# A change to a kernel

A Trainium2 kernel in raw Bass. Each change is traced through the code before it is run; then its result is given, and at the end why.

## The inputs

From the reference program:

~~~python
D_MODEL = 1024
BATCH = 1
SEQ = 256
DEPTH = 2
CHUNK = 64
N_MIXERS = 4
N_A = len(range(0, DEPTH, N_MIXERS))
N_B = len(range(1, DEPTH, N_MIXERS))
N_C = len(range(2, DEPTH, N_MIXERS))
N_D = len(range(3, DEPTH, N_MIXERS))
EPS = 1e-6
Q_BLOCK = 128
MLA_HEADS = 16
MLA_NOPE = 64
MLA_ROPE = 32
MLA_QK = MLA_NOPE + MLA_ROPE
MLA_V = 64
MLA_Q_RANK = 384
MLA_KV_RANK = 256
ROPE_BASE = 10000.0
ML_HEADS = 4
ML_QK = D_MODEL // 8
ML_V = D_MODEL // 4
GATE_CAP = 15.0
GLA_HEADS = 4
GLA_K = D_MODEL // 8
GLA_V = D_MODEL // 4
GLA_GATE_RANK = 16
GLA_TAU = 16.0
CONV_WIDTH = 31
D_FF = 4 * D_MODEL
N_A_LAYERS = DEPTH // 2
N_B_LAYERS = DEPTH - N_A_LAYERS
D_FF_2 = 2816
CONV_WIDTH_2 = 3
N_HEADS = 16
N_KV_GROUPS = 4
HEADS_PER_GROUP = N_HEADS // N_KV_GROUPS
HEAD_DIM = D_MODEL // N_HEADS
N_BRANCH = 3
CMP_BLOCK = 32
CMP_STRIDE = 16
CMP_HIDDEN = 2 * HEAD_DIM
SLC_BLOCK = 64
N_SELECT = 16
WINDOW = 512
N_BUCKETS = 32
MAX_EXACT = N_BUCKETS // 2
MAX_DISTANCE = 4096
NEG = -1e30
def setup_inputs(seed=0):
    out = dict(first_inputs(seed))
    for name, value in second_inputs(seed + 1).items():
        if name != "x":
            out[name + "_2"] = value
    return out
def setup_inputs(seed=0):
    import zlib
    import numpy as np
    out = dict(_drawn_inputs(seed))
    spreads = {}
    factors = {'norm_mix': 2.83,
     'mla_q_norm': 8.0,
     'mla_kv_norm': 8.0,
     'mla_q_gain': 8.0,
     'mla_k_gain': 8.0,
     'mlstm_head_norm': 6.938,
     'ffn1_norm_2': 8.0,
     'mix_norm_2': 3.63,
     'ffn2_norm_2': 21.486,
     'attn_q_norm_2': 27.336,
     'kv_norm_2': 26.603,
     'k_norm_2': 23.448,
     'cmp_pe_k_2': 106.845,
     'cmp_pe_v_2': 199.555,
     'rel_bias_2': 29.062}
    for name, (base, spread) in spreads.items():
        noise = np.random.default_rng([zlib.crc32(name.encode()), seed]).standard_normal(out[name].shape)
        drawn = base * np.exp(spread * noise) if base else spread * noise
        out[name] = __import__('jax').numpy.asarray(drawn.astype(out[name].dtype))
    for name, factor in factors.items():
        out[name] = (out[name] * factor).astype(out[name].dtype)
    return out
~~~

## The kernel

This version passes the check below. Parts that the changes do not touch are left out, as marked.

~~~python
from contextlib import ExitStack
import numpy as np
import concourse.bass as bass
from concourse import mybir
F32 = mybir.dt.float32
F32R = mybir.dt.float32r
ACT = mybir.ActivationFunctionType
ALU = mybir.AluOpType
AX_X = mybir.AxisListType.X
P = 128
S = 256
TB = S // P
D = 1024
KD = D // P
BLK = 8
TILE = BLK * P
RING = 4
BANK = 512
# ... lines 19 to 21 left out
H, NOPE, ROPE, VD = 16, 64, 32, 64
# ... lines 23 to 28 left out
FF2 = 2816 // P
# ... lines 30 to 44 left out
TILE0, OUT0 = {}, {}
N_TILES = N_OUTS = 0
for _name, _tiles, _outs in STAGES:
    TILE0[_name], OUT0[_name] = N_TILES, N_OUTS
    N_TILES, N_OUTS = N_TILES + _tiles, N_OUTS + _outs
VEC = {}
# ... lines 51 to 55 left out
    VEC[_name] = N_VEC
# ... lines 57 to 92 left out
    for tb in range(TB):
# ... lines 94 to 96 left out
def build(nc, x_in, tiles, vecs, rows, consts, rel_bias, w1c_k, w1c_v, w2c_k, w2c_v, y_out):
    ctx = ExitStack()
    with ctx:
# ... lines 100 to 107 left out
        with nc.sbuf_tensor("w1c_all", [P, 2 * 16 * P], F32) as w1c_all:
# ... lines 109 to 124 left out
        with nc.sbuf_tensor("os", [P, KD * 2 * S], F32R) as os_:
# ... lines 126 to 133 left out
        with nc.sbuf_tensor("hs", [P, FF1 * 2 * S], F32R) as hs:
# ... lines 135 to 138 left out
        psum = ctx.enter_context(nc.psum_tensor("psum", [P, 8 * BANK], F32))
# ... lines 140 to 147 left out
        hi_ready, lo_ready = sem("hi_ready"), sem("lo_ready")
        tile_done = sem("tile_done")
        out_read = sem("out_read")
# ... lines 151 to 157 left out
        xhi_ready, xs_ready = sem("xhi_ready"), sem("xs_ready")
        hid_ready, hhi_ready, hs_ready = sem("hid_ready"), sem("hhi_ready"), sem("hs_ready")
# ... lines 160 to 169 left out
        a_pT, a_pTs, a_pv, a_o = (sem(f"a_{n}") for n in ("pT", "pTs", "pv", "o"))
        o_turn = {n: sem(f"turn_{n}") for n in ("o_a", "o_m", "o_n")}
        m_gates, m_tanh, m_rows, m_at, m_cols, m_floor, m_bcd, m_st, m_logw, m_exp, m_ptd = (
            sem(f"m_{n}") for n in ("gates", "tanh", "rows", "at", "cols", "floor", "bcd", "st", "logw", "exp", "ptd"))
        m_one_, m_num, m_hd, m_sqd, m_stdd, m_sig, m_gated = (sem(f"m_{n}") for n in ("one", "num", "hd", "sqd", "stdd", "sig", "gated"))
# ... lines 175 to 181 left out
        n_q, n_s, n_log, n_max, n_exp, n_pT, n_pTd, n_pv, n_od = (
            sem(f"n_{n}") for n in ("q", "s", "log", "max", "exp", "pT", "pTd", "pv", "od"))
        half0, hid0, sil0, n_half, n_hid, n_sil = {}, {}, {}, 0, 0, 0
        for name, _, outs in STAGES:
# ... lines 186 to 191 left out
        RES = [n for n, _, _ in STAGES if n.split("_")[0] in ("wo", "down", "out", "cout")]
# ... lines 193 to 207 left out
        o_tok = part(0, TB * H * VD)
# ... lines 209 to 212 left out
        HEAD_SQ = [(k_tok[:, tb * 1024:(tb + 1) * 1024], NOPE, 2 * H + tb * H) for tb in range(TB)] + [(kr_tok, ROPE, 4 * H)]
# ... lines 214 to 256 left out
        m_h = part(9856, TB * D)
# ... lines 258 to 272 left out
        no_tok = part(2048, TB * D)
# ... lines 274 to 297 left out
        XS0, n_xs = {}, 0
# ... lines 299 to 310 left out
        def _(sp):
# ... lines 312 to 319 left out
            with sp.Fori(1, N_TILES // RING) as i:
                for s in range(RING):
                    sp.wait_ge(lo_ready, i * RING + (s + 1 - RING))
                    sp.dma_start(raw[s][:, :], tiles[bass.ds(i * RING + s, 1)].rearrange("o p n -> p (o n)")).then_inc(tile_loaded[s], 16)
            for t in range(N_TILES // RING * RING, N_TILES):
                s = t % RING
                sp.wait_ge(lo_ready, t + 1 - RING)
                sp.dma_start(raw[s][:, :], tiles[t]).then_inc(tile_loaded[s], 16)
            for k in range(KD):
                sp.wait_ge(out_read, OUT0["out_3"] + k + 1)
# ... lines 330 to 333 left out
        def _(pool):
# ... lines 335 to 339 left out
            def take_lo(s, t):
                pool.wait_ge(hi_ready, t + 1)
                pool.tensor_tensor(w_lo[s][:, :], raw[s][:, :], w_hi[s][:, :].bitcast(F32), ALU.subtract).then_inc(lo_ready, 1)
# ... lines 343 to 364 left out
            pool.wait_ge(out_read, OUT0["uq"] + 6)
# ... lines 366 to 379 left out
            tiles_between(before + RING, TILE0["wo_n"] + RING)
# ... lines 381 to 392 left out
        def _(act):
            def split(t, q=0):
# ... lines 395 to 398 left out
                if t >= RING:
                    act.wait_ge(tile_done, q * RING + (t + 1 - RING))
                act.activation(w_hi[s][:, :], raw[s][:, :], ACT.Copy).then_inc(hi_ready, 1)
            def take_half(name, b, o, t, q=0, p=slice(None)):
                act.wait_ge(tile_done, t + 1)
                if not (isinstance(o, int) and OUT0[name] + o < 4):
                    act.wait_ge(out_read, o + (OUT0[name] - 3))
# ... lines 406 to 414 left out
            def split_x(dst, src, gain):
                act.activation(dst, src, ACT.Copy, scale=gain).then_inc(xhi_ready, 1)
# ... lines 417 to 424 left out
            def residual(name, per, outs=KD):
                t0, o0 = TILE0[name], OUT0[name]
                last = name == RES[-1]
                gain = 0 if last else VEC[NEXT[name]]
                def four(i):
                    for u in range(4):
                        for j in range(per):
                            split(t0 + u * per + j + RING, i * per)
                        if not last:
                            act.wait_ge(out_read, i * 4 + (o0 + u + 1))
# ... lines 435 to 442 left out
            def up(name):
                t0, o0 = TILE0[name], OUT0[name]
                with act.Fori(0, FF1 // 4) as i:
                    for u in range(4):
                        take_half(name, (o0 + u) % 4, i * 4 + u, i * 4 + (t0 + u))
                        split(t0 + u + RING, i)
                        act.wait_ge(hid_ready, i * 4 + (hid0[name] + u + 1))
                        act.activation(at(hs, i * (8 * S) + u * 2 * S, S), fsum[(o0 + u) % 4][:, :], ACT.Copy).then_inc(hhi_ready, 1)
            def glu(name, between=None):
                t0, o0 = TILE0[name], OUT0[name]
                between = between or {}
                def four(i):
                    for u in range(4):
                        take_half(name, (o0 + u) % 4, i * 4 + u, i * 4 + (t0 + u))
                        split(t0 + u + RING, i)
                        if u % 2 == 0:
                            act.wait_ge(scaled, i * 4 + (half0[name] + u + 1))
                            act.activation(sil[u // 2][:, :], fsum[(o0 + u) % 4][:, :], ACT.Silu).then_inc(sil_ready, 1)
                        else:
                            act.wait_ge(hid_ready, i * 2 + (hid0[name] + u // 2 + 1))
# ... lines 463 to 471 left out
            def conv():
                name = "cin"
                t0, o0 = TILE0[name], OUT0[name]
                with act.Fori(0, KD // 4) as i:
                    for u in range(12):
                        take_half(name, (o0 + u) % 4, i * 12 + u, i * 12 + (t0 + u))
                        split(t0 + u + RING, i * 3)
                        if u % 3 == 2:
                            m = u // 3
                            act.wait_ge(hid_ready, i * 4 + (hid0[name] + m + 1))
                            act.activation(at(hs, i * (8 * S) + m * 2 * S, S), conv_y[m % 2], ACT.Copy).then_inc(hhi_ready, 1)
            def mla():
# ... lines 484 to 495 left out
                def squares(n):
                    src = HEAD_SQ[n][0]
                    if n >= 3:
                        act.wait_ge(head_sum, n - 2)
                    act.activation(mscr[n % 3][:, 0:src.shape[-1]], src, ACT.Square).then_inc(head_sq, 1)
                split(tq)
                act.wait_ge(out_read, OUT0["uk"] + 4)
# ... lines 503 to 508 left out
                act.wait_ge(out_read, OUT0["uq"] + 4)
# ... lines 510 to 513 left out
                act.wait_ge(out_read, OUT0["uq"] + 6)
# ... lines 515 to 521 left out
                def exps(i, u):
                    act.wait_ge(a_max, i * 4 + (u + 1))
                    for tb, (a, z) in enumerate([(0, P), (P, 3 * P)]):
                        act.activation(prob[u % 2][:, a:z], bank(2 + u % 2, a, z), ACT.Exp, scale=at(rstd, i * 4 + (tb * H + u), 1),
                                       bias=nmx[u][:, tb:tb + 1], accum_out=rsum[u][:, tb:tb + 1]).then_inc(a_exp, 1)
# ... lines 527 to 542 left out
            def out_hi(name, chunks=range(KD), gain=None):
                for k in chunks:
                    act.wait_ge(o_turn[name], k + 1)
                    act.activation(hi_part(os_, k), bank(5 + k % 3, 0, S), ACT.Copy,
                                   scale=1.0 if gain is None else vec[:, gain + k:gain + k + 1]).then_inc(xhi_ready, 1)
            def mlstm():
# ... lines 549 to 562 left out
                def exps(h):
                    act.wait_ge(m_logw, h + 1)
                    act.activation(m_w[h], m_w[h], ACT.Exp).then_inc(m_exp, 1)
                def squares(h):
                    act.wait_ge(m_hd, h + 1)
                    for tb in range(TB):
                        n = len(squares.done)
                        if n:
                            act.wait_ge(m_sqd, n)
                        act.activation(m_sq, m_h[:, tb * D + h * MV:tb * D + (h + 1) * MV], ACT.Square,
                                       accum_out=m_ss[:, tb * MH + h:tb * MH + h + 1]).then_inc(m_sqd, 1)
                        squares.done.append((h, tb))
                squares.done = []
                def gates(g):
                    for tb in range(TB):
                        o = OUT0["mo"] + 2 * g + tb
                        act.wait_ge(tile_done, TILE0["mo"] + 4 * g + 4)
                        act.wait_ge(out_read, o)
                        act.activation(m_o[:, tb * D + g * 512:tb * D + (g + 1) * 512], bank(o % 4), ACT.Sigmoid,
                                       scale=rstd[:, tb:tb + 1]).then_inc(out_read, 1)
                def roots():
# ... lines 584 to 599 stand in the diff
                for k in range(KD):
                    split_x(hi_part(os_, k), x[:, k * S:(k + 1) * S], vec[:, VEC["pre_1"] + k:VEC["pre_1"] + k + 1])
                act.wait_ge(out_read, OUT0["kv"] + 4)
                for tb in range(TB):
# ... lines 604 to 622 left out
            def nsa():
                t0 = TILE0["nq"]
                root("mid_1")
                used("ngate", 1)
                act.wait_ge(out_read, OUT0["ngate"] + 2)
                act.activation(n_gate, n_gate, ACT.Sigmoid).then_inc(n_sig, 1)
                used("nq", 4)
                def squares(g):
                    act.wait_ge(out_read, OUT0["nq"] + 2 * g + 2)
                    if g:
                        act.wait_ge(n_sum, 2)
                    for tb in range(TB):
                        act.activation(n_sq[:, tb * 512:(tb + 1) * 512], nq_tok[:, tb * D + g * 512:tb * D + (g + 1) * 512],
                                       ACT.Square).then_inc(n_sqd, 1)
                def roots(g):
# ... lines 638 to 640 left out
                def queries_turned(g):
                    act.wait_ge(n_turn, g + 1)
                    for b in range(2):
                        act.activation(n_qTa[:, (2 * g + b) * 512:(2 * g + b + 1) * 512], bank(4 + b), ACT.Copy).then_inc(n_qTd, 1)
# ... lines 645 to 663 left out
                def exps(i, w):
                    act.wait_ge(n_max, i * 4 + (w + 1))
                    for br in range(2):
                        for tb, (a, z) in enumerate([(0, P), (P, 3 * P)]):
                            m = 2 * tb + br
                            act.activation(n_p[w % 2][:, br * 384 + a:br * 384 + z], n_l[w % 2][:, br * 384 + a:br * 384 + z], ACT.Exp,
                                           bias=n_nmx[w][:, m:m + 1], accum_out=n_rs[w][:, m:m + 1]).then_inc(n_exp, 1)
# ... lines 671 to 676 left out
                squares(0)
                split(t0 + 4 + RING)
                roots(0)
                queries_turned(0)
                split(t0 + 5 + RING)
                queries(0, 0)
                queries(0, 1)
                compressed_exps(0)
                split(t0 + 6 + RING)
# ... lines 686 to 695 stand in the diff
                    last = isinstance(i, int) and i == HG - 1
                    for w in range(4):
                        if w % 2 == 0 and not last:
                            queries(i + 1, w // 2)
                        probs_turned(i, w)
                        if not (last and w >= 2):
                            exps(i if w < 2 else i + 1, (w + 2) % 4)
                four(0)
                with act.Fori(1, HG - 1) as i:
                    four(i)
                four(HG - 1)
                out_hi("o_n")
# ... lines 708 to 710 left out
            for k in range(KD):
                split_x(hi_part(xs, k), x[:, k * S:(k + 1) * S], vec[:, VEC["mix_0"] + k:VEC["mix_0"] + k + 1])
# ... lines 713 to 722 left out
            residual("wo_a", 1)
            root("ffn_0")
            up("up_0")
            residual("down_0", 4)
# ... lines 727 to 744 left out
            act.wait_ge(tile_done, TILE0["out_2"])
# ... lines 746 to 755 left out
        def _(dve):
# ... lines 757 to 772 left out
            def rest_x(dst, src, gain, hi, count):
                dve.wait_ge(xhi_ready, count)
                dve.scalar_tensor_tensor(out=dst, in0=src, scalar=gain, in1=hi_of(hi), op0=ALU.mult, op1=ALU.subtract).then_inc(xs_ready, 1)
# ... lines 776 to 779 left out
            def add_halves(name, b, u, dst, i=0, per=0, a=0, z=S, p=slice(None)):
                dve.wait_ge(half_ready, i * per + (half0[name] + u + 1))
                return dve.tensor_tensor(dst, bank(b, a, z, p), half[b][p, a:z], ALU.add).then_inc(out_read, 1)
            def output(name, u, dst=None, i=0, per=0, p=slice(None)):
# ... lines 784 to 786 left out
                dve.wait_ge(out_read, i * per + (OUT0[name] + u + 1))
# ... lines 788 to 792 left out
            def token_major(name, outs, dst, tiles_, col=0):
                for o in range(outs):
                    d = dst(o)
                    dve.wait_ge(tile_done, TILE0[name] + tiles_(o))
                    dve.tensor_scalar(d, bank((OUT0[name] + o) % 4, 0, d.shape[-1]), rstd[:, col + o % 2:col + o % 2 + 1], None, ALU.mult)\
                       .then_inc(out_read, 1)
            def residual(name, per, scale=1.0):
                t0, o0, no = TILE0[name], OUT0[name], RES.index(name)
                with dve.Fori(0, KD // 4) as i:
                    for u in range(4):
                        b = (o0 + u) % 4
                        xo = at(x, i * (4 * S) + u * S, S)
                        dve.wait_ge(tile_done, i * (4 * per) + (t0 + (u + 1) * per))
# ... lines 806 to 808 left out
                        dve.scalar_tensor_tensor(out=xo, in0=bank(b, S, 2 * S), scalar=scale, in1=xo, op0=ALU.mult, op1=ALU.add)\
                           .then_inc(out_read, 1)
# ... lines 811 to 818 left out
            def h_lo(name, src, chunk, count):
                dve.wait_ge(hhi_ready, count)
                dve.tensor_tensor(at(hs, chunk + S, S), src, hi_of(at(hs, chunk, S)), ALU.subtract).then_inc(hs_ready, 1)
# ... lines 822 to 829 left out
            def glu(name, between=None):
                h0 = hid0[name]
                between = between or {}
# ... lines 833 to 871 left out
            def out_lo(name, chunks=range(KD), gain=None):
                for k in chunks:
                    dve.wait_ge(xhi_ready, XS0[name] + k + 1)
                    dve.scalar_tensor_tensor(out=lo_part(os_, k), in0=bank(5 + k % 3, 0, S),
                                             scalar=1.0 if gain is None else vec[:, gain + k:gain + k + 1],
                                             in1=hi_of(hi_part(os_, k)), op0=ALU.mult, op1=ALU.subtract).then_inc(xs_ready, 1)
            def mla():
# ... lines 879 to 891 left out
                def head_sums(n):
                    src, d, first = HEAD_SQ[n]
# ... lines 894 to 897 left out
                def up_kv(name, dst, g):
                    for tb in range(TB):
                        last = {"uk": 1 + g, "uv": 1 + g, "uq": (2, 3, 5)[g]}[name]
                        dve.wait_ge(tile_done, TILE0[name] + last)
                        n = dst.shape[-1] // TB
                        col = (4 if name == "uq" else 6) + tb
                        dve.tensor_scalar(dst[:, tb * n + g * 512:tb * n + (g + 1) * 512], bank((OUT0[name] + 2 * g + tb) % 4),
                                          rstd[:, col:col + 1], None, ALU.mult).then_inc(out_read, 1)
# ... lines 906 to 928 left out
                dve.wait_ge(out_read, OUT0["uv"] + 4)
                then(dve.reciprocal(rstd[:, 0:2 * H], std[:, 0:2 * H]))
                then(dve.tensor_scalar(rstd[:, 0:2 * H], rstd[:, 0:2 * H], QK ** -0.5, None, ALU.mult))
                def maxima(i, u):
                    b = 2 + u % 2
                    dve.wait_ge(a_s, i * 4 + (u + 1))
                    dve.tensor_reduce(mx[u][:, 0:1], bank(b, 0, P), AX_X, ALU.max)
                    then(dve.tensor_reduce(mx[u][:, 1:2], bank(b, P, 3 * P), AX_X, ALU.max))
                    h = i * 4 + u
                    r = rstd[:, 0:2 * H].rearrange("p (t h) -> p t h", t=TB)
                    r = r[:, :, h:h + 1] if isinstance(i, int) else r[:, :, bass.ds(h, 1)]
                    dve.scalar_tensor_tensor(out=nmx[u].unsqueeze(2), in0=mx[u].unsqueeze(2), scalar=-1.0, in1=r, op0=ALU.mult, op1=ALU.mult)\
                       .then_inc(a_max, 1)
                def outputs(i, u):
# ... lines 943 to 949 left out
                    ins.then_inc(a_o, 1)
# ... lines 951 to 962 left out
            def mlstm():
                for o, (dst, b) in enumerate(((m_ti, "b_i"), (m_tf, "b_f"))):
                    output("mgate", o, dst, p=slice(0, MH))
                    dve.wait_ge(scaled, half0["mgate"] + o + 1)
                    dve.tensor_scalar(dst, dst, vec[0:MH, VEC[b]:VEC[b] + 1], None, ALU.add).then_inc(m_gates, 1)
# ... lines 968 to 995 left out
                def values(g):
                    v4 = m_v.rearrange("p (t h c) -> p t h c", t=TB, h=MH)
                    for tb in range(TB):
                        dve.wait_ge(tile_done, TILE0["mv"] + 4 * g + 4)
                        dve.tensor_scalar(v4[:, tb, 2 * g:2 * g + 2, 0:MV], bank((OUT0["mv"] + 2 * g + tb) % 4).rearrange("p (h c) -> p h c", h=2),
                                          rstd[:, tb:tb + 1], None, ALU.mult).then_inc(out_read, 1)
                def head(h):
# ... lines 1003 to 1010 left out
                    then(dve.tensor_tensor(m_dn[h], m_dn[h], floor, ALU.max))
                    then(dve.reciprocal(m_dn[h], m_dn[h]))
                    for tb in range(TB):
                        ins = dve.tensor_scalar(m_h[:, tb * D + h * MV:tb * D + (h + 1) * MV], bank(b + tb, 0, MV), m_dn[h][:, tb:tb + 1],
# ... lines 1015 to 1023 stand in the diff
                    ins.then_inc(m_gated, 1)
                columns()
                exponents(0)
                exponents(1)
# ... lines 1028 to 1032 left out
                weights(2)
                weights(3)
                values(1)
                for h in range(MH):
                    head(h)
# ... lines 1038 to 1046 stand in the diff
                rest_all("pre_1", os_)
                for tb in range(TB):
                    dve.wait_ge(c_sqd, tb + 1)
                    dve.tensor_reduce(c_ss[:, tb * 8:(tb + 1) * 8], c_sq[tb].rearrange("p (n d) -> p n d", d=DH), AX_X, ALU.add)\
                       .then_inc(c_sum, 1)
                for j, pe_at in enumerate((VEC["pe_k"], VEC["pe_v"])):
                    then(dve.memset(c_dup[j][:, G * S:], 0.0))
                    dve.tensor_copy(c_dup[j][:, G * S:G * S + CBLOCK:2], vec[:, pe_at:pe_at + CBLOCK // 2])
                for o in range(8):
                    b = (OUT0["kvc"] + o) % 4
                    dst = c_dup[o // G][:, (o % G) * S:(o % G + 1) * S]
                    add_halves("kvc", b, o, fsum[b][:, :])
                    dve.wait_ge(out_read, OUT0["kvc"] + o + 1)
                    dve.tensor_tensor(dst[0:DH, :], fsum[b][0:DH, :], rb[0:DH, :], ALU.mult)
                    dve.tensor_tensor(dst[DH:P, 0:S - 1], fsum[b][DH:P, 1:S], rb[DH:P, 1:S], ALU.mult).then_inc(scaled, 1)
            def keys():
# ... lines 1063 to 1067 left out
                then(dve.tensor_tensor(gains, gains, row[:, ROW["nq"]:ROW["nq"] + DH].unsqueeze(1).to_broadcast([P, 2, DH]), ALU.mult))
# ... lines 1069 to 1073 left out
            def keys_turned():
# ... lines 1075 to 1077 left out
            def compression_bias():
# ... lines 1079 to 1082 left out
            def compressed():
# ... lines 1084 to 1099 left out
            def nsa():
# ... lines 1101 to 1106 left out
                def evacuate(g):
                    for tb in range(TB):
                        dve.wait_ge(tile_done, TILE0["nq"] + 4 * g + 4)
                        dve.tensor_scalar(nq_tok[:, tb * D + g * 512:tb * D + (g + 1) * 512], bank((OUT0["nq"] + 2 * g + tb) % 4),
                                          rstd[:, tb:tb + 1], None, ALU.mult).then_inc(out_read, 1)
# ... lines 1112 to 1140 left out
                def compressed_scales(g):
                    dve.wait_ge(n_cexp, 2 * g + 2)
                    mine = slice(8 * g, 8 * g + 8)
                    for tb, c in enumerate((NC0, NC)):
                        ins = dve.tensor_reduce(crs3[:, tb, mine], cl3[tb][:, mine, 0:c], AX_X, ALU.add)
                    then(ins)
                    then(dve.reciprocal(crs3[:, :, mine], crs3[:, :, mine]))
                    then(dve.tensor_tensor(csc3[:, :, mine], crs3[:, :, mine], gate4[:, :, mine, 0], ALU.mult))
                    valid = const("valid", 0, TB).unsqueeze(2).to_broadcast([P, TB, 8])
                    then(dve.tensor_tensor(csc3[:, :, mine], csc3[:, :, mine], valid, ALU.mult))
# ... lines 1151 to 1156 left out
                def logits(i, w):
                    e, log = w % 2, n_l[w % 2].rearrange("p (b c) -> p b c", b=2)
                    dve.wait_ge(n_s, i * 4 + (w + 1))
                    if not (isinstance(i, int) and 4 * i + w < 2):
                        dve.wait_ge(n_exp, i * 16 + 4 * (w - 1))
                    scores = psum[:, 2 * e * BANK:(2 * e + 2) * BANK].rearrange("p (b c) -> p b c", b=2)
                    for tb, (a, z) in enumerate([(0, P), (P, 3 * P)]):
                        table = at(bias, i * (4 * S) + (w * S + (P if tb == 0 else 0)), z - a)
                        ins = dve.scalar_tensor_tensor(out=log[:, :, a:z], in0=scores[:, :, a:z], scalar=at(n_r, i * 4 + (tb * H + w), 1),
                                                       in1=table.unsqueeze(1).to_broadcast([P, 2, z - a]), op0=ALU.mult, op1=ALU.add)
                    ins.then_inc(n_log, 1)
                def maxima(i, w):
                    log = n_l[w % 2].rearrange("p (b c) -> p b c", b=2)
                    dve.wait_ge(n_log, i * 4 + (w + 1))
                    dve.tensor_reduce(n_mx[w][:, 0:2], log[:, :, 0:P], AX_X, ALU.max)
                    then(dve.tensor_reduce(n_mx[w][:, 2:4], log[:, :, P:3 * P], AX_X, ALU.max))
                    dve.tensor_scalar(n_nmx[w], n_mx[w], -1.0, None, ALU.mult).then_inc(n_max, 1)
                def scales(i, w):
                    dve.wait_ge(n_exp, i * 16 + 4 * (w + 1))
                    then(dve.reciprocal(n_sc[w], n_rs[w]))
                    h = i * 4 + w
                    g = gate4[:, :, h:h + 1, 1:3] if isinstance(i, int) else gate4[:, :, bass.ds(h, 1), 1:3]
                    sc = n_sc[w].rearrange("p (t o b) -> p t o b", t=TB, o=1)
                    dve.tensor_tensor(sc, sc, g, ALU.mult).then_inc(n_gs, 1)
                def outputs(i, w):
                    dve.wait_ge(n_pv, i * 4 + (w + 1))
                    first, b = i * (4 * DH) + w * DH, 6 + w % 2
                    o = no_tok.rearrange("p (t c) -> p t c", t=TB)
                    o = o[:, :, first:first + DH] if isinstance(i, int) else o[:, :, bass.ds(first, DH)]
                    pv = bank(b, 0, TB * P).rearrange("p (t c) -> p t c", t=TB)[:, :, w % 2 * DH:(w % 2 + 1) * DH]
                    dve.tensor_tensor(o, pv, o, ALU.add).then_inc(n_od, 1)
# ... lines 1188 to 1192 left out
                token_major("ngate", 2, lambda o: n_gate[:, o * 3 * H:(o + 1) * 3 * H], lambda o: 1)
# ... lines 1194 to 1196 left out
                dve.wait_ge(n_sig, 1)
                dve.wait_ge(bias_in, 16 * (P // COPIES))
                compressed_logits(0)
                compressed_scales(0)
# ... lines 1201 to 1215 stand in the diff
                    for w in range(4):
                        two_on = (i if w < 2 else i + 1, (w + 2) % 4)
                        if not (last and w >= 2):
                            logits(*two_on)
                        if not (last and w == 3):
                            scales(i if w < 3 else i + 1, (w + 1) % 4)
                        if not (last and w >= 2):
                            maxima(*two_on)
# ... lines 1224 to 1226 left out
                with dve.Fori(1, HG - 1) as i:
# ... lines 1228 to 1234 left out
                out_lo("o_n")
# ... lines 1236 to 1246 left out
            residual("wo_a", 1)
            norm("ffn_0")
            up("up_0")
            residual("down_0", 4)
            norm("mix_1")
            mlstm()
            residual("wo_m", 1)
            norm("ffn_1")
            up("up_1")
            residual("down_1", 4)
            norm("pre_0")
            glu("glu_0")
            residual("out_0", FF2_TILES, 0.5)
            norm("mid_0")
            conv()
            residual("cout", 1)
            norm("post_0")
            glu("glu_1")
# ... lines 1265 to 1271 stand in the diff
            residual("wo_n", 1)
            norm("post_1")
            glu("glu_3")
            residual("out_3", FF2_TILES, 0.5)
        @block.tensor
        def _(pe):
            def product(out_bank, lhs, k, src, first, last, hi=0):
                s, c = lhs
                chunk = k * 2 * S
                pe.matmul(bank(out_bank), w_hi[s][:, c:c + P], src[:, chunk:chunk + 2 * S], start=first, stop=False)
                return pe.matmul(bank(out_bank, 0, S), w_lo[s][:, c:c + P], src[:, chunk:chunk + S], start=False, stop=last)
# ... lines 1283 to 1300 left out
            def feature(name, outs, xs_name, src=xs, norm_=None, between=None, norm_at=0):
                between = between or {}
                t0, o0 = TILE0[name], OUT0[name]
                def one(u, i=0, wait_x=False):
                    s, b = (t0 + u) % RING, (o0 + u) % 4
                    pe.wait_ge(lo_ready, i * 4 + (t0 + u + 1))
                    if not (isinstance(i, int) and o0 + u + 4 * i < 4):
                        pe.wait_ge(out_read, i * 4 + (o0 + u - 3))
                    for k in range(KD):
                        if wait_x:
# ... lines 1311 to 1317 stand in the diff
                        between[u]()
# ... lines 1319 to 1327 stand in the diff
                    for u in range(4):
                        b = (o0 + u) % 4
                        pe.wait_ge(out_read, i * 4 + (o0 + u - 3))
                        for j in range(per):
                            t = t0 + u * per + j
                            pe.wait_ge(lo_ready, i * (4 * per) + (t + 1))
                            n = min(BLK, chunks - j * BLK)
                            for k in range(n):
                                c = j * BLK + k
                                if u == 0:
# ... lines 1338 to 1343 stand in the diff
                    g, c = divmod(n, chunks)
                    s, col = (t0 + n // 2) % RING, n % 2 * 512
                    pe.wait_ge(lo_ready, t0 + n // 2 + 1)
                    if c == 0:
                        pe.wait_ge(out_read, o0 + 2 * g + 1 - 3)
                    if xs_name and g == 0:
                        pe.wait_ge(xs_ready, XS0[xs_name] + k0 + c + 1)
                    for tb in range(TB):
                        x_hi, x_lo = (src[:, (k0 + c) * 2 * S + part_ * S + tb * P:][:, 0:P] for part_ in range(2))
                        out = bank((o0 + 2 * g + tb) % 4)
# ... lines 1354 to 1356 left out
                    if n % 2 == 1 or n == groups * chunks - 1:
                        ins.then_inc(tile_done, 1)
                    if norm_ and n == chunks // 2:
                        sums(norm_)
                    if between and n in between:
                        between[n]()
            def narrow(name, width, xs_name=None):
                t0, o0 = TILE0[name], OUT0[name]
                s = t0 % RING
                pe.wait_ge(lo_ready, t0 + 1)
                pe.wait_ge(out_read, o0 + 1 - 3)
                for tb in range(TB):
                    for k in range(KD):
                        if xs_name and tb == 0:
                            pe.wait_ge(xs_ready, XS0[xs_name] + k + 1)
                        x_hi, x_lo = (xs[:, k * 2 * S + part_ * S + tb * P:][:, 0:P] for part_ in range(2))
                        out = bank((o0 + tb) % 4, 0, width)
# ... lines 1374 to 1377 left out
                ins.then_inc(tile_done, 1)
            def turn_outputs(name, src, ready, chunks=range(KD)):
                pe.wait_ge(*ready)
                for k in chunks:
                    if k >= 3:
                        pe.wait_ge(xs_ready, XS0[name] + k - 2)
                    for tb in range(TB):
                        ins = pe.transpose(bank(5 + k % 3, tb * P, (tb + 1) * P), src[:, tb * D + k * P:tb * D + (k + 1) * P], ident)
                    ins.then_inc(o_turn[name], 1)
            def mla():
# ... lines 1388 to 1396 left out
                def turn(i, u):
# ... lines 1398 to 1401 left out
                    for n, src in enumerate((q_st, k_st)):
                        src = src[u // 2].rearrange("p (t h d) -> p t h d", t=TB, h=2)
                        for tb in range(TB):
                            at_ = (n * TB + tb) * P
                            ins = pe.transpose(bank(u % 2, at_, at_ + P, slice(0, QK)), src[:, tb, u % 2, :], ident)
                    ins.then_inc(a_turn, 1)
                def scores(i, u):
                    pe.wait_ge(a_qkT, i * 4 + (u + 1))
                    if not (isinstance(i, int) and 4 * i + u < 2):
                        pe.wait_ge(a_exp, i * 8 + 2 * (u - 1))
                    qk, b = qkT[u % 2][0:QK + TB, :], 2 + u % 2
                    pe.matmul(bank(b, 0, P), qk[:, 0:P], qk[:, S:S + P], start=True, stop=True)
                    pe.matmul(bank(b, P, 3 * P), qk[:, P:S], qk[:, S:2 * S], start=True, stop=True).then_inc(a_s, 1)
# ... lines 1415 to 1421 left out
                def values(i, u):
                    pe.wait_ge(a_pTs, i * 4 + (u + 1))
                    if not (isinstance(i, int) and 4 * i + u < 2):
                        pe.wait_ge(a_o, i * 4 + (u - 1))
# ... lines 1426 to 1430 left out
                pe.wait_ge(out_read, OUT0["uv"] + 4)
                pe.wait_ge(a_mask, 2)
                turn(0, 0)
                turn(0, 1)
                scores(0, 0)
                turn(0, 2)
                scores(0, 1)
# ... lines 1438 to 1444 stand in the diff
                    for n, src in enumerate((m_a, m_nm)):
                        for tb in range(TB):
                            col = (n * TB + tb) * MH
                            ins = pe.transpose(bank(7, col, col + MH), src[:, tb * P:(tb + 1) * P], con[0:MH, CONST["ident"]:CONST["ident"] + MH])
                    ins.then_inc(m_at, 1)
                def scores(h):
                    if h >= 2:
                        pe.wait_ge(m_logw, h - 1)
                    pe.matmul(bank(4 + h % 2, 0, S), const("select", h * P, (h + 1) * P, slice(0, MH)), m_ng, start=True, stop=True)\
                      .then_inc(m_bcd, 1)
                    if h == 1:
                        pe.wait_ge(m_cols, 1)
                    if h >= 2:
                        pe.wait_ge(m_ptd, h - 1)
                    q, k = (m_qk[:, (n * MH + h) * S:(n * MH + h + 1) * S] for n in range(2))
                    pe.matmul(bank(6 + h % 2, 0, S), k[:, 0:P], q, start=True, stop=True)
                    pe.matmul(bank(6 + h % 2, S, S + P), k[:, P:S], q[:, P:S], start=True, stop=True).then_inc(m_st, 1)
                def numerators(h):
# ... lines 1463 to 1467 left out
                    pe.wait_ge(out_read, OUT0["mv"] + (2 if h < 2 else 4))
                    b, w = 4 + 2 * (h % 2), m_w[h]
                    v = [m_v[:, (tb * MH + h) * (MV + 1):(tb * MH + h + 1) * (MV + 1)] for tb in range(TB)]
                    pe.matmul(bank(b, 0, MV + 1), w[:, 0:P], v[0], start=True, stop=True)
                    pe.matmul(bank(b + 1, 0, MV + 1), w[:, P:2 * P], v[0], start=True, stop=False)
                    pe.matmul(bank(b + 1, 0, MV + 1), w[:, 2 * P:3 * P], v[1], start=False, stop=True).then_inc(m_num, 1)
                feature("mgate", 2, "mix_1", norm_="mix_1")
# ... lines 1475 to 1484 stand in the diff
            def keys_turned():
                pe.wait_ge(c_kn, 1)
                for b in range(4):
                    for tb in range(TB):
# ... lines 1489 to 1491 left out
            def compress():
# ... lines 1493 to 1500 left out
            def compressed():
# ... lines 1502 to 1506 left out
            def compressed_sums():
                pe.wait_ge(c_kcsqd, 1)
                pe.matmul(bank(5, 64, 64 + G * NC), const("blockdiag", 0, P), c_kcsq, start=True, stop=True).then_inc(c_kcss, 1)
            def nsa():
                def turn_queries(g):
                    pe.wait_ge(out_read, OUT0["nq"] + 2 * g + 2)
# ... lines 1513 to 1519 left out
                def compressed_scores(g):
                    pe.wait_ge(n_qTd, 2 * g + 2)
                    if g:
                        pe.wait_ge(n_co, 1)
                    for j in range(4):
                        for tb in range(TB):
                            at_ = (4 * g + j) * S + tb * P
                            ins = pe.matmul(bank(6, tb * P + j * 32, tb * P + j * 32 + 2 * NC), n_qTa[:, at_:at_ + P],
                                            kcT[:, j % 2 * 2 * NC:(j % 2 + 1) * 2 * NC], start=True, stop=True)
                    ins.then_inc(n_cs, 1)
# ... lines 1530 to 1544 left out
                def scores(i, w):
                    gp, e = w // 2, w % 2
                    pe.wait_ge(n_q, i * 4 + 2 * (gp + 1))
                    if not (isinstance(i, int) and 4 * i + w < 2):
                        pe.wait_ge(n_log, i * 4 + (w - 1))
                    for br in range(2):
                        q, k = n_qT[gp][e], kT[:, (br * 2 + gp) * S:(br * 2 + gp + 1) * S]
                        pe.matmul(bank(2 * e + br, 0, P), q[:, 0:P], k[:, 0:P], start=True, stop=True)
                        ins = pe.matmul(bank(2 * e + br, P, 3 * P), q[:, P:S], k, start=True, stop=True)
                    ins.then_inc(n_s, 1)
# ... lines 1555 to 1566 left out
                def values(i, w):
# ... lines 1568 to 1570 left out
                    else:
                        pe.wait_ge(n_od, i * 4 + (w - 1))
# ... lines 1573 to 1578 left out
                    ins.then_inc(n_pv, 1)
                narrow("ngate", 3 * H, "mid_1")
                sums("mid_1")
                pe.wait_ge(c_end, 2)
# ... lines 1583 to 1594 stand in the diff
                        if not (last and w >= 1):
                            scores(i if w < 1 else i + 1, (w + 3) % 4)
                        turn_probs(i, w)
                        if not (first and w == 0):
                            values(i if w else i - 1, (w - 1) % 4)
                four(0)
                with pe.Fori(1, HG - 1) as i:
# ... lines 1602 to 1629 stand in the diff
    k, m = w.shape[0] // P, w.shape[1] // P
    per = -(-k // BLK)
    out = np.zeros((m, P, per * BLK, P), np.float32)
    out[:, :, :k] = w.reshape(k, P, m, P).transpose(2, 1, 0, 3)
# ... lines 1634 to 1647 left out
def kernel(**inputs):
# ... lines 1649 to 1658 left out
    glu, out, mlp1, mlp2 = {}, {}, a["ffn_w1"], a["ffn_w2"]
    for n, (which, layer) in enumerate((("ffn1", 0), ("ffn2", 0), ("ffn1", 1), ("ffn2", 1))):
        w = a[f"{which}_w_in_2"][layer]
        glu[n] = feature_tiles(interleave(w[:, :FF2 * P], w[:, FF2 * P:]))
# ... lines 1663 to 1708 left out
~~~

## The check

Each version is built for the chip and then run in the instruction-level simulator with its race detector on. The run must end, and the outputs must be finite and agree with the reference within bounds. A version can fail by a data race, a semaphore race, a deadlock, NaN or inf, wrong values, a read of memory that it has not written, or a refusal by the build. The simulator fills memory that was never written with NaN and refuses most reads of bytes that still belong to an earlier tile.

## Change 1, to the kernel above

~~~diff
--- before.py
+++ after.py
@@ -584,16 +584,17 @@
                     act.wait_ge(m_sqd, TB * MH)
                     act.activation(m_sr, m_ss, ACT.Sqrt, bias=eps[:, 0:1], scale=1.0 / MV).then_inc(m_stdd, 1)
                 between = {("mv", 1): [floors, lambda: exps(0)], ("mv", 2): [lambda: exps(1)], ("mv", 3): [lambda: exps(2)],
-                           ("mv", 4): [lambda: exps(3)], ("mo", 1): [lambda: squares(0)], ("mo", 2): [lambda: squares(1)],
-                           ("mo", 3): [lambda: squares(2)], ("mo", 4): [lambda: gates(0), lambda: squares(3), roots],
-                           ("mo", 6): [lambda: out_hi("o_m", range(4), VEC["head_norm"])]}
+                           ("mv", 4): [lambda: exps(3)], ("mo", 1): [lambda: squares(0)],
+                           ("mo", 2): [lambda: squares(1), lambda: squares(2)], ("mo", 3): [lambda: squares(3), roots],
+                           ("mo", 4): [lambda: gates(0)]}
                 for name in ("mv", "mo"):
                     for j in range(8):
                         split(TILE0[name] + j + RING)
                         for step in between.get((name, j), []):
                             step()
+                out_hi("o_m", range(3), VEC["head_norm"])
                 gates(1)
-                out_hi("o_m", range(4, KD), VEC["head_norm"])
+                out_hi("o_m", range(3, KD), VEC["head_norm"])
             def nsa_kv():
                 root("kvn")
                 used("kv", 8)
@@ -686,10 +687,10 @@
                 compressed_turned(0)
                 split(t0 + 7 + RING)
                 squares(1)
+                queries_turned(1)
                 roots(1)
-                queries_turned(1)
+                exps(0, 0)
                 compressed_exps(1)
-                exps(0, 0)
                 compressed_turned(1)
                 exps(0, 1)
                 def four(i):
@@ -1015,9 +1016,9 @@
                                                 None, ALU.mult)
                     ins.then_inc(m_hd, 1)
                 def gate(g):
-                    dve.wait_ge(out_read, OUT0["mo"] + 2 * g + 2)
-                    for h in (2 * g, 2 * g + 1):
-                        for tb in range(TB):
+                    for tb in range(TB):
+                        dve.wait_ge(out_read, OUT0["mo"] + 2 * g + tb + 1)
+                        for h in (2 * g, 2 * g + 1):
                             out = m_h[:, tb * D + h * MV:tb * D + (h + 1) * MV]
                             ins = dve.scalar_tensor_tensor(out=out, in0=out, scalar=m_r[:, tb * MH + h:tb * MH + h + 1],
                                                            in1=m_o[:, tb * D + h * MV:tb * D + (h + 1) * MV], op0=ALU.mult, op1=ALU.mult)
@@ -1038,9 +1039,9 @@
                 dve.wait_ge(m_stdd, 1)
                 then(dve.reciprocal(m_r, m_sr))
                 gate(0)
-                out_lo("o_m", range(4), VEC["head_norm"])
+                out_lo("o_m", range(3), VEC["head_norm"])
                 gate(1)
-                out_lo("o_m", range(4, KD), VEC["head_norm"])
+                out_lo("o_m", range(3, KD), VEC["head_norm"])
             def nsa_kv():
                 token_major("kv", 4, lambda o: (kn_tok if o < 2 else vtok)[:, (o % 2) * 512:(o % 2 + 1) * 512],
                             lambda o: 4 * (1 + o // 2))
@@ -1201,15 +1202,15 @@
                 evacuate(1)
                 query_sums(1)
                 compressed_outputs(0)
+                logits(0, 0)
+                maxima(0, 0)
                 query_scales(1)
                 compressed_logits(1)
-                logits(0, 0)
-                maxima(0, 0)
-                compressed_scales(1)
                 logits(0, 1)
                 maxima(0, 1)
+                compressed_scales(1)
+                scales(0, 0)
                 compressed_outputs(1)
-                scales(0, 0)
                 dve.wait_ge(n_co, 2)
                 def four(i):
                     first, last = (isinstance(i, int) and i == j for j in (0, HG - 1))
@@ -1265,7 +1266,7 @@
             residual("out_1", FF2_TILES, 0.5)
             norm("kvn")
             nsa_kv()
-            glu("glu_2", {0: keys, 2: keys_turned, 9: compression_bias, 15: compressed})
+            glu("glu_2", {0: keys, 4: keys_turned, 9: compression_bias, 15: compressed})
             residual("out_2", FF2_TILES, 0.5)
             norm("mid_1")
             nsa()
@@ -1311,7 +1312,7 @@
                             pe.wait_ge(xs_ready, XS0[xs_name] + k + 1)
                         ins = product(b, (s, k * P), k, src, k == 0, k == KD - 1)
                     ins.then_inc(tile_done, 1)
-                head = outs if outs % 4 else min(outs, max(1, max(between, default=0) // 4 + 1) * 4)
+                head = outs if outs < 16 else (outs - 4) % 8 + 4 + max(between, default=0) // 8 * 8
                 for u in range(head):
                     one(u, 0, u == 0)
                     if u in between:
@@ -1319,9 +1320,9 @@
                     if norm_ and u == norm_at:
                         sums(norm_)
                 if head < outs:
-                    with pe.Fori(head // 4, outs // 4) as i:
-                        for u in range(4):
-                            one(u, i)
+                    with pe.Fori(0, (outs - head) // 8) as i:
+                        for u in range(8):
+                            one(head + u, i * 2)
             def residual(name, per, chunks, src, ready):
                 t0, o0 = TILE0[name], OUT0[name]
                 with pe.Fori(0, KD // 4) as i:
@@ -1338,6 +1339,22 @@
                                     pe.wait_ge(*ready(c))
                                 ins = product(b, (t % RING, k * P), c, src, c == 0, c == chunks - 1)
                             ins.then_inc(tile_done, 1)
+            def residual_pair(name, src, ready, between=None):
+                between = between or {}
+                t0, o0 = TILE0[name], OUT0[name]
+                for o in range(0, KD, 2):
+                    for c in range(KD):
+                        for u in (o, o + 1):
+                            if c == 0:
+                                pe.wait_ge(out_read, o0 + u - 3)
+                                pe.wait_ge(lo_ready, t0 + u + 1)
+                            if o == 0 and u == 0:
+                                pe.wait_ge(*ready(c))
+                            ins = product((o0 + u) % 4, ((t0 + u) % RING, c * P), c, src, c == 0, c == KD - 1)
+                            if c == KD - 1:
+                                ins.then_inc(tile_done, 1)
+                        if o == 0 and c in between:
+                            between[c]()
             def token_major(name, groups, chunks, k0=0, xs_name=None, src=xs, norm_=None, between=None):
                 t0, o0 = TILE0[name], OUT0[name]
                 for n in range(groups * chunks):
@@ -1438,7 +1455,7 @@
                 turn_probs(0, 0)
                 heads_loop(pe, lambda i, u: ahead(turn, i, u, 3), lambda i, u: ahead(scores, i, u, 2), values,
                            lambda i, u: ahead(turn_probs, i, u, 1))
-                turn_outputs("o_a", o_tok, (a_o, H))
+                turn_outputs("o_a", o_tok, (a_o, H), range(3))
             def mlstm():
                 def turn_rows():
                     pe.wait_ge(m_rows, 1)
@@ -1475,10 +1492,8 @@
                 feature("mqk", 8, "mix_1")
                 token_major("mv", 2, KD, between={0: turn_rows, 1: lambda: scores(0), 3: lambda: scores(1), 5: lambda: scores(2),
                                                   7: lambda: scores(3)})
-                token_major("mo", 2, KD, between={1: lambda: numerators(0), 3: lambda: numerators(1), 5: lambda: numerators(2),
-                                                  7: lambda: numerators(3), 13: lambda: turn_outputs("o_m", m_h, (m_gated, 1), range(3)),
-                                                  14: lambda: turn_outputs("o_m", m_h, (m_gated, 1), range(3, 4))})
-                turn_outputs("o_m", m_h, (m_gated, 2), range(4, KD))
+                token_major("mo", 2, KD, between={1: lambda: numerators(0), 2: lambda: numerators(1), 4: lambda: numerators(2),
+                                                  5: lambda: numerators(3), 14: lambda: turn_outputs("o_m", m_h, (m_gated, 1), range(3))})
             def nsa_kv():
                 token_major("kv", 2, KD, 0, "kvn", xs, "kvn")
                 feature("kvc", 8, "kvn")
@@ -1583,12 +1598,13 @@
                 token_major("nq", 2, KD, between={9: lambda: turn_queries(0), 11: lambda: compressed_scores(0),
                                                   13: lambda: compressed_turn(0), 15: lambda: compressed_values(0)})
                 turn_queries(1)
-                compressed_scores(1)
+                pe.wait_ge(out_read, OUT0["nq"] + 4)
                 scores(0, 0)
                 scores(0, 1)
+                compressed_scores(1)
                 compressed_turn(1)
+                scores(0, 2)
                 compressed_values(1)
-                scores(0, 2)
                 def four(i):
                     first, last = (isinstance(i, int) and i == j for j in (0, HG - 1))
                     for w in range(4):
@@ -1602,28 +1618,32 @@
                     four(i)
                 four(HG - 1)
                 values(HG - 1, 3)
-                turn_outputs("o_n", no_tok, (n_od, H))
+                turn_outputs("o_n", no_tok, (n_od, H), range(3))
+            def turn_others(name, src, ready):
+                return {c: lambda c=c: turn_outputs(name, src, ready, [c + 3]) for c in range(KD - 3)}
             def after(event, first):
                 return lambda c: (event, first + c + 1)
             mla()
-            residual("wo_a", 1, KD, os_, after(xs_ready, XS0["o_a"]))
+            residual_pair("wo_a", os_, after(xs_ready, XS0["o_a"]), turn_others("o_a", o_tok, (a_o, H)))
             feature("up_0", FF1, "ffn_0", norm_="ffn_0")
             residual("down_0", FF1 // BLK, FF1, hs, after(hs_ready, hid0["up_0"]))
             mlstm()
-            residual("wo_m", 1, KD, os_, after(xs_ready, XS0["o_m"]))
+            residual_pair("wo_m", os_, after(xs_ready, XS0["o_m"]),
+                          {0: lambda: turn_outputs("o_m", m_h, (m_gated, 1), [3]), 3: lambda: turn_outputs("o_m", m_h, (m_gated, 2), [4, 5, 6]),
+                           4: lambda: turn_outputs("o_m", m_h, (m_gated, 2), [7])})
             feature("up_1", FF1, "ffn_1", norm_="ffn_1")
             residual("down_1", FF1 // BLK, FF1, hs, after(hs_ready, hid0["up_1"]))
             feature("glu_0", 2 * FF2, "pre_0", norm_="pre_0")
             residual("out_0", FF2_TILES, FF2, hs, after(hs_ready, hid0["glu_0"]))
             feature("cin", 3 * KD, "mid_0", norm_="mid_0")
-            residual("cout", 1, KD, hs, after(hs_ready, hid0["cin"]))
+            residual_pair("cout", hs, after(hs_ready, hid0["cin"]))
             feature("glu_1", 2 * FF2, "post_0", norm_="post_0")
             residual("out_1", FF2_TILES, FF2, hs, after(hs_ready, hid0["glu_1"]))
             nsa_kv()
-            feature("glu_2", 2 * FF2, "pre_1", os_, between={1: keys_turned, 8: compress, 11: compressed, 13: compressed_sums})
+            feature("glu_2", 2 * FF2, "pre_1", os_, between={3: keys_turned, 8: compress, 11: compressed, 13: compressed_sums})
             residual("out_2", FF2_TILES, FF2, hs, after(hs_ready, hid0["glu_2"]))
             nsa()
-            residual("wo_n", 1, KD, os_, after(xs_ready, XS0["o_n"]))
+            residual_pair("wo_n", os_, after(xs_ready, XS0["o_n"]), turn_others("o_n", no_tok, (n_od, H)))
             feature("glu_3", 2 * FF2, "post_1", norm_="post_1")
             residual("out_3", FF2_TILES, FF2, hs, after(hs_ready, hid0["glu_3"]))
 def feature_tiles(w):
~~~

### Trace

1. Hunks in order.
   - ACT `mlstm`: `squares`, `roots`, `gates(0)` move to other tile positions; `out_hi("o_m")` is cut at 3 instead of 4 (banks 5-7, `os_`, `xhi_ready`).
   - ACT `nsa`: `queries_turned(1)` before `roots(1)`, `exps(0, 0)` before `compressed_exps(1)`.
   - DVE `gate`: `tb` outer, one `out_read` wait per `tb`.
   - DVE `out_lo("o_m")` cut at 3.
   - DVE `nsa`: `logits(0, 0)`, `maxima`, `scales(0, 0)` earlier.
   - DVE `glu_2`: `keys_turned` at 4.
   - PE `feature`: new `head` formula, loop of 8 tiles.
   - PE `residual_pair`: new, two banks interleaved, with `between`.
   - PE `mla`, `mlstm`: `turn_outputs` shortened, `numerators` earlier.
   - PE `nsa`: order of `scores` and compressed work.
   - PE calls: `residual_pair` for wo_a, wo_m, cout, wo_n; `glu_2` keys become 3, 8, 11, 13.

2. ACT and PE in `mlstm`. Could the new positions wait on each other? PE calls `numerators(0)` after n=1, `(1)` after 2, `(2)` after 4, `(3)` after 5. ACT at mo j=1 splits after `tile_done` mo+2 (n=3), then `squares(0)` needs head 0. At j=2 the split needs mo+3, signalled at n=5 before `numerators(3)`; `squares(2)` needs head 2, fed by `numerators(2)` at n=4. At j=3 the split needs mo+4 (n=7), and `squares(3)` needs head 3, fed at n=5. PE at n=14 needs `lo_ready` mo+8, from the split at j=3, ahead of `squares(3)`. The inner waits of `numerators` are partly left out; the printed part asks only for `out_read` of mv. No cycle shows.

3. `turn_outputs("o_m", ..., range(3))` after n=14 waits `m_gated` 1. DVE `gate(0)` needs `m_stdd` (ACT `roots`, j=3) and `out_read` mo+1 and mo+2 (ACT `gates(0)`, j=4, whose split needs only mo+5, n=9). ACT blocks on mo+8 (n=15) only at j=7. Closed. In `gate`, the per-`tb` wait matches ACT's increment per `tb`, and ACT `gates` writes 512 columns per `tb`, which hold both heads read.

4. `out_hi`/`out_lo` cut at 3. Chunks 0-2 use banks 5, 6, 7. ACT then does `gates(1)` (`tile_done` mo+8, reached after n=15), then chunks 3-7. DVE does `gate(1)` after `out_lo(range(3))`. Chunk 3 is heads 0-1 (columns 384-511), so `m_gated` 1 is enough for it; chunks 4-7 wait for 2.

5. `residual_pair`. Banks: does the pair overwrite a bank still to be read? It waits `out_read` o0+u-3 for each u, the same distance of four banks as `residual` has. Slots (t0+u)%4: the split of t0+4 waits for `tile_done` t0+1. For o=0, `tile_done` reaches t0+1, then t0+2, in PE order; the Trainium skill says matmuls start and complete in program order. For o=4, u=5 needs `lo_ready` t0+6; ACT splits t0+5 after `tile_done` t0+2 and `out_read` o0+1, both free of o=4. No cycle.

6. The `between` of the pairs. For wo_a and wo_n, chunk c+3 is turned after product c, and needs `xs_ready` c+1, already waited at c. Chunk 5 is turned at c=2, before c=5 asks for it. For wo_m, at c=0 chunk 3 needs one; at c=3 chunks 4, 5, 6 need 2, 3, 4, and four are in; at c=4 chunk 7 needs five. The transposes go to banks 5-7 and the sums to 0-3, so no open accumulation group loses its bits. cout passes no `between`.

7. The `feature` head. `head = outs if outs < 16 else (outs - 4) % 8 + 4 + max(between, default=0) // 8 * 8`.
   - up (FF1 = 32, taking `D_FF` 4096 over 128): 28 % 8 + 4 = 8, then (32-8)//8 = 3 trips of 8.
   - cin, 24: 20 % 8 + 4 = 8, two trips.
   - glu without `between`, 44: 40 % 8 + 4 = 4, five trips.
   Loop indices: `one(head + u, i * 2)` waits for `lo_ready` at 8·trip + t0+head+u+1; for glu_0 the first trip starts at tile 4, the middle trip 2 at 20, the last trip 4 ends at 43. Slots and banks repeat every 4. This part is sound.

8. The same formula for `glu_2`: FF2 = 2816//128 = 22, outs = 44, keys 3, 8, 11, 13. max = 13, 13 // 8 * 8 = 8, and head = 0 + 4 + 8 = 12. Does `for u in range(head)` reach 13? It covers 0 to 11. Keys 3, 8 and 11 are called. Tile 13 falls in the `Fori` of (44-12)//8 = 4 trips, whose body is `one(head + u, i * 2)` alone, with no `between`. The old formula gave (13//4 + 1)*4 = 16 and reached it.

9. What is lost: `compressed_sums`, that is the wait on `c_kcsqd` and `pe.matmul(bank(5, 64, 64 + G * NC), const("blockdiag", 0, P), c_kcsq, ...).then_inc(c_kcss, 1)`. It is the only printed increment of `c_kcss`, and no other call of `compressed_sums` appears in the diff. The waiter is in left-out lines (the norm of the compressed keys). These sums come from PE into PSUM, so another engine has to wait for them before it reads; a cross-engine consumer needs the semaphore. That consumer then waits for 1 for ever, the compressed stage does not end, and PE's printed `pe.wait_ge(c_end, 2)` in `nsa` would also starve if `c_end` follows it.

10. Remaining places. DVE `keys_turned` at 4 follows PE's at u=3, which needs `c_kn` from `keys` at 0; consistent. In `nsa`, DVE does `compressed_outputs(0)` before `logits(0, 0)`; PE does `scores(0, 0)` (banks 0-1) before `compressed_scores(1)`, which waits `n_co` 1, given earlier. `scores(0, 2)` needs `n_log` 1, given by `logits(0, 0)`. `scales(0, 0)` needs `n_exp` 4; ACT's `exps(0, 0)` gives two and the wait is `4 * (w + 1)`.

11. Correction to step 10: `exps` increments once for each of two branches and two `tb`, so one call gives four, and `scales(0, 0)` is satisfied by `exps(0, 0)`, which waits only for `n_max` 1. No cycle there.

12. Ranking. The dropped call at key 13 is certain on every schedule; nothing printed before glu_2 breaks. The expected failure is a wait on `c_kcss` that is never met: a deadlock in the compressed-key stage of glu_2. The left-out waiter is the only residual doubt; without it, the result would be an unsynchronised read of stale PSUM instead.

Verdict before the run: it deadlocks (chance of passing: 3 in 100).

### Result

The version deadlocked.

~~~text
DeadlockException: Deadlock detected!
simulate(): machine quiescent with 11 timeline(s) still parked — deadlock:
  The program has branches, so an instruction said to be still to come may never run.
  Core 0: ACT is stuck at I-2769 (Activation, kernel.py:623): c_kcss (Sem176) is 0 and must be >= 1. Nothing found on this core adds to it.
  Core 0: PL is stuck at I-277 (TensorTensor, kernel.py:342): hi_ready (Sem104) is 387 and must be >= 388. ACT I-2775 (Activation, kernel.py:401) would add 1, but comes 4 instructions after I-2769, where ACT is stuck; 54 more instructions would add to it.
  Core 0: DVE is stuck at I-6392 (TensorTensor, kernel.py:783): half_ready (Sem108) is 213 and must be >= 214. ACT I-2772 (Activation, kernel.py:406) would add 1, but comes 2 instructions after I-2769, where ACT is stuck; 9 more instructions would add to it.
  Core 0: PE is stuck at I-12581 (RegisterAlu, just before kernel.py:1282): lo_ready (Sem105) is 387 and must be >= 388. PL I-265 (TensorTensor, kernel.py:3
~~~

## Trying a fix

Steps 8 and 9 found it: ACT's wait for `c_kcss` at 1 has no adder because `head` is 12 and key 13 lies in the `Fori`. PL, DVE and PE are stuck behind ACT; PE's line is cut. `head` must exceed the last key.

~~~diff
--- before.py
+++ after.py
@@ -1313,5 +1313,5 @@
                         ins = product(b, (s, k * P), k, src, k == 0, k == KD - 1)
                     ins.then_inc(tile_done, 1)
-                head = outs if outs < 16 else (outs - 4) % 8 + 4 + max(between, default=0) // 8 * 8
+                head = outs if outs < 16 else (outs - 4) % 8 + 4 + (max(between, default=0) + 4) // 8 * 8
                 for u in range(head):
                     one(u, 0, u == 0)
~~~

For `glu_2`, 17 // 8 * 8 is 16, so `head` is 20: key 13 is reached and three trips of 8 cover 20 to 43. Without `between` the added term stays 0, so up, cin and the other glu calls keep their heads. The base is at least 4, which puts `head` above any last key. The remaining risk is the reordered `nsa` and its `wo_n` pair, which the deadlock hid; their printed waits show no cycle. Chance of passing: 85 in 100.

The patched version passed the check.

The pass confirms that `head` of 20 for `glu_2` reaches key 13 and that nothing the deadlock hid in `nsa` or its pair fails in the simulator; the patched version was not run on a chip. The patch cures the fault. It gives up one rolled trip of that call, three in place of four, and keeps the loop of 8. No run tested the other hunks alone. No other printed place needs mending.

## Why change 1 failed

Every key of `between` must lie below `head`: `feature` calls `between[u]()` only in `for u in range(head)`, and the `pe.Fori` after it runs `one(head + u, i * 2)` and nothing else. The rule comes from the code. Before the change, `head` was (13 // 4 + 1) * 4 = 16, which covered the last key. A chip would hang too (not run): the Trainium skill's page on hangs lists an unsatisfiable semaphore wait as a cause.

The trace in hindsight. The forecast was right, by the real cause; steps 8 and 9 decided it, and both hold. Three statements are false. Step 1: `gates(0)` does not move to another tile position; it stands at ("mo", 4) before and after, and `squares(2)`, `squares(3)` and `roots` are what move. Step 4: "Chunk 3 is heads 0-1 (columns 384-511)"; a head has 256 columns, so those columns are head 1 alone, and `m_gated` 1 still covers them. Step 10: "ACT's `exps(0, 0)` gives two"; two branches times two blocks give four, as step 11 put right. The waiter was in left-out lines, which step 9 inferred; the message settles it as an ACT Activation. Step 9's remark on `c_end` was a guess, and step 12's alternative of an unsynchronised read did not occur. Step 2 rested partly on the left-out waits of `numerators`; the patched version, which keeps those orders, passes.

To carry over. When the split between an unrolled head and a rolled loop changes, evaluate the new head for every call that passes hooks, and check that the largest hook index is below it; a hook that is never called takes its semaphore increment with it.
